# A change to a kernel

A Trainium2 kernel in raw Bass. Each change is traced through the code before it is run; then its result is given, and at the end why.

## The inputs

From the reference program:

~~~python
D_MODEL = 1024
BATCH = 1
SEQ = 512
DEPTH = 2
DEC_BATCH = 8
DEC_SEQ = 1
PAST_LEN = 512
PAGE_SIZE = 128
N_SB_LAYERS = (DEPTH + 1) // 2
N_RET_LAYERS = DEPTH // 2
SB_HEADS = 8
SB_HEAD_DIM = 64
SB_WIDTH = SB_HEADS * SB_HEAD_DIM
QBLOCK = 128
SB_BIAS_INIT = -6.0
POOL_WINDOWS = (2, 4, 8, 16)
POOL_GROUP = 128
POOL_WIDTH = len(POOL_WINDOWS) * POOL_GROUP
POOL_BUF = max(POOL_WINDOWS) - 1
EVEN_IN = 3 * SB_WIDTH + POOL_WIDTH
EVEN_MIX = SB_WIDTH + POOL_WIDTH
RET_HEADS = 4
RET_QK_DIM = 256
RET_V_DIM = 512
RET_QK_WIDTH = RET_HEADS * RET_QK_DIM
RET_V_WIDTH = RET_HEADS * RET_V_DIM
ODD_IN = 2 * RET_QK_WIDTH + 2 * RET_V_WIDTH
RET_CHUNK = 128
ROPE_BASE = 10000.0
D_FF = 2816
N_SUB = 3
NORM_EPS = 1e-6
kernel_name = 'hybrid_stickbreak_pool_retention_step'
_drawn_inputs = setup_inputs
def setup_inputs(seed: int = 0) -> dict:
    key = jax.random.key(seed)
    ks = jax.random.split(key, 22)
    f32 = jnp.float32
    n_pages = PAST_LEN // PAGE_SIZE
    n_used = DEC_BATCH * n_pages
    n_phys = n_used + max(1, n_used // 4)
    nrm = lambda k, shape, s: jax.random.normal(k, shape, f32) * s
    page_table = jax.random.permutation(ks[8], n_phys)[:n_used].reshape(DEC_BATCH, n_pages).astype(jnp.int32)
    return {
        'x_prompt': nrm(ks[0], (BATCH, SEQ, D_MODEL), 1.0),
        'x_sample': nrm(ks[1], (DEC_BATCH, DEC_SEQ, D_MODEL), 1.0),
        'c_prompt': nrm(ks[2], (BATCH, D_MODEL), 1.0),
        'c_sample': nrm(ks[3], (DEC_BATCH, D_MODEL), 1.0),
        'cache_k': nrm(ks[4], (N_SB_LAYERS, n_phys, PAGE_SIZE, SB_HEADS, SB_HEAD_DIM), 1.0),
        'cache_v': nrm(ks[5], (N_SB_LAYERS, n_phys, PAGE_SIZE, SB_HEADS, SB_HEAD_DIM), 1.0),
        'state_pool': nrm(ks[6], (N_SB_LAYERS, DEC_BATCH, POOL_BUF, POOL_WIDTH), 1.0),
        'state_ret': nrm(ks[7], (N_RET_LAYERS, DEC_BATCH, RET_HEADS, RET_QK_DIM, RET_V_DIM), 0.5),
        'page_table': page_table,
        'w_ada': nrm(ks[9], (DEPTH, D_MODEL, N_SUB * 3 * D_MODEL), 0.5 * D_MODEL ** -0.5),
        'b_ada': nrm(ks[10], (DEPTH, N_SUB * 3 * D_MODEL), 0.01),
        'norm_pre': 1.0 + nrm(ks[11], (DEPTH, N_SUB, D_MODEL), 0.05),
        'norm_post': 1.0 + nrm(ks[12], (DEPTH, N_SUB, D_MODEL), 0.05),
        'ffn_w_in': nrm(ks[13], (DEPTH, 2, D_MODEL, 2 * D_FF), D_MODEL ** -0.5),
        'ffn_w_out': nrm(ks[14], (DEPTH, 2, D_FF, D_MODEL), D_FF ** -0.5),
        'w_in_even': nrm(ks[15], (N_SB_LAYERS, D_MODEL, EVEN_IN), D_MODEL ** -0.5),
        'sb_bias': SB_BIAS_INIT + nrm(ks[21], (N_SB_LAYERS, SB_HEADS), 0.1),
        'pool_w': nrm(ks[16], (N_SB_LAYERS, len(POOL_WINDOWS), POOL_GROUP, POOL_GROUP), POOL_GROUP ** -0.5),
        'pool_scale': 1.0 + nrm(ks[17], (N_SB_LAYERS, POOL_WIDTH), 0.1),
        'w_out_even': nrm(ks[18], (N_SB_LAYERS, EVEN_MIX, D_MODEL), EVEN_MIX ** -0.5),
        'w_in_odd': nrm(ks[19], (N_RET_LAYERS, D_MODEL, ODD_IN), D_MODEL ** -0.5),
        'w_out_odd': nrm(ks[20], (N_RET_LAYERS, RET_V_WIDTH, D_MODEL), RET_V_WIDTH ** -0.5),
    }
def setup_inputs(seed=0):
    import zlib
    import numpy as np
    out = dict(_drawn_inputs(seed))
    spreads = {}
    factors = {'sb_bias': 8.0}
    for name, (base, spread) in spreads.items():
        noise = np.random.default_rng([zlib.crc32(name.encode()), seed]).standard_normal(out[name].shape)
        drawn = base * np.exp(spread * noise) if base else spread * noise
        out[name] = __import__('jax').numpy.asarray(drawn.astype(out[name].dtype))
    for name, factor in factors.items():
        out[name] = (out[name] * factor).astype(out[name].dtype)
    return out
~~~

## The kernel

This version passes the check below. Parts that the changes do not touch are left out, as marked.

~~~python
from contextlib import ExitStack
import concourse.bass as bass
from concourse import mybir
F32 = mybir.dt.float32
F32R = mybir.dt.float32r
I32 = mybir.dt.int32
ACT = mybir.ActivationFunctionType
ALU = mybir.AluOpType
AX = mybir.AxisListType
P = 128
DM = 1024
SEQ = 512
NS = 8
KC = DM // P
HP = SEQ // 2
HS = NS // 2
HT = HP + HS
FF = 2816
FC = FF // P
NB = 1 + NS
HEADS = 8
HD = 64
PAST = 512
PAGES = PAST // P
PHYS = 40
WINDOWS = (2, 4, 8, 16)
BUF = 15
RH = 4
# ... lines 29 to 31 left out
W8 = 8 * P
W11 = 11 * P
PLAN = [("in0", 2 * FC, W8), ("out0", 16, W11), ("evin", 16, W8), ("evout", 8, W8),
        ("in1", 2 * FC, W8), ("out1", 16, W11), ("in2", 2 * FC, W8), ("out2", 16, W11),
        ("odin", 48, W8), ("odout", 16, W8), ("in3", 2 * FC, W8), ("out3", 16, W11)]
BASE, WIDTH = {}, []
for _name, _n, _w in PLAN:
    BASE[_name] = len(WIDTH)
# ... lines 40 to 47 stand in the diff
                 w_in, w_out, w_even, w_evout, w_odd, w_odout, bias_b, pool_w, pool_s, rope_c, rope_s, decay,
                 gammas, pool_r, y_t, k_t, v_t, pool_p, pool_n, ret_p, ret_n):
    with ExitStack() as ctx:
        def sem(name):
            return ctx.enter_context(nc.semaphore(name))
        top = [nc.sbuf_base + (-nc.sbuf_base) % 64]
        def at(name, shape, offset, dt=F32):
            return nc.alloc_sbuf_tensor_at(name, [P] + shape, dt, offset=offset)
# ... lines 56 to 64 left out
        X = sb("X", [KC, 2, HT])
# ... lines 66 to 70 left out
        G_at = top[0]
# ... lines 72 to 77 stand in the diff
        AW = sb("AW", [2, W8])
        MOD = sb("MOD", [CHUNKS, NB])
        CS = sb("CS", [KC, NB])
        SA1 = sb("SA1", [CHUNKS])
        SA2 = sb("SA2", [CHUNKS])
        ONES = sb("ONES", [P])
        ACC = sb("ACC", [2, HT])
        sq_at = top[0]
        SQ = sb("SQ", [2, 2, HT])
# ... lines 87 to 93 left out
        SR = sb("SR", [2, RV])
# ... lines 95 to 105 left out
        KV = at("KV", [2, PAGES, 4 * P], g); g += size([2, PAGES, 4 * P])
# ... lines 107 to 110 left out
        UP = at("UP", [4, 16 + SEQ], g); g += size([4, 16 + SEQ])
# ... lines 112 to 117 left out
        PT = at("PT", [NS * PAGES], g, I32); g += size([32])
# ... lines 119 to 128 left out
        UA = at("UA", [4, 16 + SEQ], hi_at)
        UB = at("UB", [4, 16 + SEQ], hi_at + size([4, 16 + SEQ]))
# ... lines 131 to 160 left out
        STATE = [SR[:, 0, :], SR[:, 1, :], SR2[:, 0, :], SR2[:, 1, :]]
        PS = [ctx.enter_context(nc.psum_tensor(f"PS{i}", [P, 2, 512], F32)) for i in range(4)]
        ST = PS[2]
        ADAP = PS[3]
# ... lines 165 to 170 stand in the diff
        hi_done = sem("hi_done"); lo_done = sem("lo_done"); unit_done = sem("unit_done")
        ada_mm = sem("ada_mm"); ada_evac = sem("ada_evac")
        gate_evac = sem("gate_evac"); up_evac = sem("up_evac"); gh_done = sem("gh_done"); gl_done = sem("gl_done")
        y_act = sem("y_act"); y_dve = sem("y_dve"); acc_step = sem("acc_step")
        sum_done = sem("sum_done"); var_ok = sem("var_ok"); ln_ok = sem("ln_ok"); exp_ok = sem("exp_ok")
# ... lines 176 to 178 left out
        h_ready = sem("h_ready")
# ... lines 180 to 182 left out
        ev_act = sem("ev_act"); ev_dve = sem("ev_dve"); ev_in = sem("ev_in"); ev_zero = sem("ev_zero")
        qb_ready = sem("qb_ready")
        kv_in = [sem("kv_in0"), sem("kv_in1")]; kv_used = sem("kv_used")
# ... lines 186 to 191 left out
        o_done = sem("o_done"); o_evac = sem("o_evac"); pv_done = sem("pv_done"); os_ready = sem("os_ready")
# ... lines 193 to 237 stand in the diff
                pe.wait_ge(kv_in[b % 2], 64 * (b // 2 + 1))
                for p in range(PAGES):
                    for t in range(4):
                        c = p * 64 + b * HEADS + 2 * t
                        last = nc.tensor.matmul(PS[2][:, 0, c:c + 2], KV[:, b % 2, p, t * P:(t + 1) * P],
                                                QB[:, t, b, :], start=True, stop=True)
                last.then_inc(kv_used, 1)
            def values_past(b):
                n = NS + b
                pe.wait_ge(kv_in[n % 2], 64 * (n // 2 + 1))
                for t in range(4):
                    for p in range(PAGES):
                        c = p * 64 + b * HEADS + 2 * t
                        last = nc.tensor.matmul(PS[3][:, 1, 64 + b * 8 + 2 * t:66 + b * 8 + 2 * t],
                                                KV[:, n % 2, p, t * P:(t + 1) * P], ZN[:, 2, c:c + 2],
                                                start=(p == 0), stop=(p == PAGES - 1))
                last.then_inc(kv_used, 1)
            for i in range(16):
                pe.wait_ge(lo_done, EV + i + 3)
# ... lines 257 to 265 stand in the diff
            pe.wait_ge(ev_act, 16)
# ... lines 267 to 284 left out
            for g in range(4):
                pe.wait_ge(vp_ready, g + 1)
                src = (UA, UB)[g % 2]
# ... lines 288 to 326 left out
            u0 = BASE["evout"]
            pe.wait_ge(ol_ready, 9)
            for n in range(8):
                pe.wait_ge(lo_done, u0 + n + 3)
                pe.wait_ge(y_act, KC + n + 1)
                pe.wait_ge(y_dve, KC + n + 1)
# ... lines 333 to 343 stand in the diff
            nc.scalar.activation(ZN[:, 1, :], ZN[:, 0, :], ACT.Abs).then_inc(zn_act, 1)
# ... lines 345 to 390 left out
            u0 = BASE["evout"]
# ... lines 392 to 396 left out
        def even_dve(dve, split_lo, evac_chunk, clear_acc, add_y):
            nc.vector.memset(UP[:, :, 0:16], 0.0)
            nc.vector.memset(QB[:], 0.0).then_inc(ev_zero, 1)
            for i in range(16):
# ... lines 401 to 403 left out
                if i == 12:
                    dve.wait_ge(ev_in, 96)
                dst = halves(QKVS[:, i, :] if i < 12 else US[:, i % 4, :, BUF])
                nc.vector.tensor_copy(dst, PS[i % 2][:, :, HP:HT]).then_inc(ev_dve, 1)
                if i == 3:
                    dve.wait_ge(ev_dve, 4)
# ... lines 410 to 418 stand in the diff
            for i in range(4):
# ... lines 420 to 423 left out
            for g in range(4):
                d = 1 << g
                src, dst = (UP, UA, UB, UA)[g], (UA, UB, UA, UB)[g]
# ... lines 427 to 429 left out
                nc.vector.tensor_tensor(dst[:, g:4, lo:528], src[:, g:4, lo:528], src[:, g:4, lo - d:528 - d],
                                        ALU.add).then_inc(pool_step, 1)
# ... lines 432 to 480 left out
            dve.wait_ge(kv_used, 2 * NS)
            for r in range(2):
                src = PS[3][r * HD:(r + 1) * HD, 1, 64:128].rearrange("p (b t r) -> p t b r", b=NS, r=2)
# ... lines 484 to 489 left out
            u0 = BASE["evout"]
# ... lines 491 to 494 left out
        def even_pool(pool):
            def mask(h, ready, done):
                pool.wait_ge(ready, h + 1)
                for j in range(4):
                    m = SP[:, h % 2, OFF[j]:OFF[j] + P]
# ... lines 500 to 510 stand in the diff
                             (v_t[:, 4 * SEQ:4 * SEQ + 32], QKVS[:, 8:12, :]),
                             (pool_p, UP[:, :, SEQ + 1:SEQ + 16]), (pool_n, US[:, :, :, 1:16])):
                pool.dma_start(dst, src).then_inc(out_done, 16)
# ... lines 514 to 516 left out
            for h in range(HEADS):
# ... lines 518 to 523 stand in the diff
        vs_done = sem("vs_done"); vs_ready = sem("vs_ready"); vr_done = sem("vr_done"); vr_evac = sem("vr_evac")
        st_in = [sem(f"st_in{i}") for i in range(4)]
        st_out = [sem(f"st_out{i}") for i in range(4)]
# ... lines 527 to 531 left out
        ogh_ready = sem("ogh_ready"); ogl_ready = sem("ogl_ready"); xs_step = sem("xs_step"); sel_ok = sem("sel_ok")
# ... lines 533 to 568 stand in the diff
                    u = head_unit(h, i)
# ... lines 570 to 572 left out
                    elif i in (3, 5):
                        pe.wait_ge(rot, 2 * h + i // 2)
                    elif i > 5:
                        pe.wait_ge(vg_evac, 8 * h + i - 5)
# ... lines 577 to 584 stand in the diff
                        pe.wait_ge(rot, 2 * h + 2)
# ... lines 586 to 656 left out
            u0 = BASE["odout"]
            for n in range(8):
                for half in range(2):
                    pe.wait_ge(lo_done, u0 + 2 * n + half + 3)
                    if half == 0:
                        pe.wait_ge(y_act, 4 * KC + n + 1)
# ... lines 663 to 674 stand in the diff
                            nc.scalar.activation(VFO[:, i - 4], PS[i % 2][:, :, 0:HT], ACT.Copy).then_inc(vg_evac, 1)
                        else:
                            nc.scalar.activation(SGO[:, i - 8], PS[i % 2][:, :, 0:HT], ACT.Silu).then_inc(vg_evac, 1)
                            for k in range(4):
                                n = 16 * h + 4 * (i - 8) + k
                                act.wait_ge(cross_done, n + 1)
                                nc.scalar.activation(STATE[n % 4], STATE[n % 4], ACT.Copy,
                                                     scale=gamma).then_inc(st_decay, 1)
                for e in range(4):
                    act.wait_ge(ret_o, 4 * h + e + 1)
                    nc.scalar.activation(OO[:, e, :, 0:HP], halves(PS[e // 2][:, e % 2, 0:SEQ]),
                                         ACT.Copy).then_inc(oo_act, 1)
                for d in range(2):
                    act.wait_ge(rp_done, 2 * h + d + 1)
                    nc.scalar.activation(RP[:, d, :], PS[2][:, d, :], ACT.Copy).then_inc(rp_evac, 1)
                for e in range(4):
                    act.wait_ge(oo_cent, 4 * h + e + 1)
                    if e >= 2:
                        act.wait_ge(osq_used, 4 * h + e - 1)
                    nc.scalar.activation(TR[:, e % 2], OO[:, e], ACT.Square).then_inc(osq, 1)
                rsqrt(counts["r"]); counts["r"] += 1
            for c in range(16):
                act.wait_ge(o32_ready, 16)
                act.wait_ge(rp_out, 32 * RH)
                nc.scalar.activation(OGH[:, c], O32[:, c], ACT.Copy).then_inc(ogh_ready, 1)
            u0 = BASE["odout"]
            for n in range(8):
                for half in range(2):
                    u = u0 + 2 * n + half + 2
                    split_hi(u - u % 2, u % 2, width(u))
                evac_y(n, n % 2, 4, u0 + 2 * n + 1)
        def odd_dve(dve, split_lo, evac_chunk, clear_acc, add_y, refine, counts):
# ... lines 707 to 732 left out
            for h in range(RH):
                gamma = 1.0 - 2.0 ** (-5 - h)
                for i in range(12):
                    u = head_unit(h, i) + 2
                    split_lo(u - u % 2, u % 2, width(u))
                    if i < 4:
                        if h + i == 0:
# ... lines 740 to 742 left out
                            for b in range(NS):
                                last = nc.vector.tensor_scalar(SEL[0:NS, b, :], ONES[0:NS, :], IDENT[0:NS, b:b + 1],
                                                               None, ALU.mult)
                            last.then_inc(sel_ok, 1)
                        dve.wait_ge(unit_done, u - 1)
                        turn(i // 2, h, i)
# ... lines 749 to 756 stand in the diff
                        dve.wait_ge(kt_done, 4 * h + t + 1)
                        nc.vector.tensor_scalar(KT[:, t, :], PS[2][:, 0, 0:2 * P], KDEC[:, h, t:t + 1], None,
                                                ALU.mult).then_inc(kt_evac, 1)
# ... lines 760 to 765 left out
                    if i >= 8:
# ... lines 767 to 769 left out
                        for k in range(4):
# ... lines 771 to 774 left out
                            nc.vector.scalar_tensor_tensor(STATE[n % 4], PS[2][:, 1, :], KRS[:, d, b:b + 1],
                                                           STATE[n % 4], ALU.mult, ALU.add).then_inc(st_new, 1)
# ... lines 777 to 801 left out
                for e in range(4):
                    nc.vector.scalar_tensor_tensor(OO[:, e], PS[2][:, :, 0:HT], -1.0 / RV, OO[:, e], ALU.mult,
                                                   ALU.add).then_inc(oo_cent, 1)
                r = counts["r"]; counts["r"] += 1
                dve.wait_ge(osq_used, 4 * h + 4)
                nc.vector.tensor_scalar(VAR[:], PS[2][:, :, 0:HT], 1.0 / RV, 1e-5, ALU.mult, ALU.add).then_inc(var_ok, 1)
                refine(r)
                for e in range(4):
                    nc.vector.tensor_tensor(OO[:, e], OO[:, e], RS[:], ALU.mult).then_inc(oo_norm, 1)
                dve.wait_ge(oo_norm, 4 * h + 4)
                for e in range(4):
                    nc.vector.tensor_tensor(O32[:, 4 * h + e], OO[:, e], SGO[:, e], ALU.mult).then_inc(o32_ready, 1)
# ... lines 814 to 818 left out
            u0 = BASE["odout"]
            for n in range(8):
                for half in range(2):
                    u = u0 + 2 * n + half + 2
                    split_lo(u - u % 2, u % 2, width(u))
# ... lines 824 to 833 stand in the diff
# ... lines 834 to 843 left out
        def _(sp):
            def load_unit(name, i, s):
                src, first = unit_src[name]
                w = WIDTH[BASE[name]]
                row = src[first + i + s]
# ... lines 849 to 874 stand in the diff
            sp.dma_start(CS[:], c_t).then_inc(c_in, 16)
# ... lines 876 to 892 stand in the diff
                sp.wait_ge(q, 256)
# ... lines 894 to 906 stand in the diff
                        pe.wait_ge(per_chunk[0], per_chunk[1] + k + 1)
                    for t, (w, x) in enumerate(((WH, xh), (WH, xl), (WL, xh))):
                        for half in range(2):
                            last = nc.tensor.matmul(
                                PS[pair][:, half, 0:HT], w[:, s, k * P:(k + 1) * P], x[:, k0 + k, half, :],
# ... lines 912 to 919 stand in the diff
                        j = 2 * i + s
                        u = u0 + 2 * j
                        wait_h = (h_ready, KC * sub) if first and s == 0 else None
                        pe.wait_ge(lo_done, u + 3)
                        pe.wait_ge(gate_evac, FC * f + j + 1)
                        products(0, 0, HH, HL, 0, KC, True, True, wait_h)
                        pe.wait_ge(lo_done, u + 4)
                        pe.wait_ge(up_evac, FC * f + j + 2)
# ... lines 928 to 942 stand in the diff
# ... lines 943 to 945 left out
# ... lines 946 to 969 stand in the diff
            even_pe(pe, products, chunk)
# ... lines 971 to 980 left out
        def _(act):
            def split_hi(i, s, w):
                if w:
                    act.wait_ge(unit_done, i + s - 1)
                    act.wait_ge(raw_in[s], 8 * i + 16)
                    nc.scalar.activation(WH[:, s, 0:w], RAW[:, s, 0:w], ACT.Copy).then_inc(hi_done, 1)
            def first_units():
                for s in range(2):
                    act.wait_ge(raw_in[s], 16)
                    nc.scalar.activation(WH[:, s, 0:W8], RAW[:, s, 0:W8], ACT.Copy).then_inc(hi_done, 1)
            def evac_y(n, pair, sub, u):
                act.wait_ge(acc_step, 9 * sub + n + 1)
                act.wait_ge(unit_done, u + 1)
                act.wait_ge(const_ok, 1)
# ... lines 995 to 1016 stand in the diff
                    for s in range(2):
                        n = 2 * i + s
                        u = o0 + 2 * n
                        split_hi(u + 2, 0, widths[2 * s])
# ... lines 1021 to 1026 left out
            def rsqrt(r):
# ... lines 1028 to 1031 left out
            def boundary(b, counts):
                if b > 0:
                    rsqrt(counts["r"]); counts["r"] += 1
                if b < 6:
                    for c in range(KC):
# ... lines 1037 to 1040 left out
                        if b == 0 and c == 0:
                            act.wait_ge(x_in, 16)
                        nc.scalar.activation(SQ[:, c % 2], X[:, c], ACT.Square).then_inc(sq_ready, 1)
                    rsqrt(counts["r"]); counts["r"] += 1
                    if b == 0:
                        act.wait_ge(ada_evac, 16 + 2)
                    for c in range(KC):
                        act.wait_ge(t_ready, KC * b + c + 1)
                        nc.scalar.activation(Y[:, c, :, 0:HP], Y[:, c, :, 0:HP], ACT.Identity,
                                             bias=MOD[:, 24 * b + c, 0:1],
                                             scale=MOD[:, 24 * b + 8 + c, 0:1]).then_inc(h32_ready, 1)
# ... lines 1052 to 1055 left out
            counts = {"r": 0}
            act.wait_ge(c_in, 16)
            nc.scalar.activation(CS[:], CS[:], ACT.Silu).then_inc(silu_c, 1)
            first_units()
# ... lines 1060 to 1072 stand in the diff
        @block.vector
        def _(dve):
# ... lines 1075 to 1079 left out
            def evac_chunk(i, s, bank=None):
                dve.wait_ge(ada_mm, i + s + 3)
                nc.vector.tensor_scalar(MOD[:, i + s, :], ADAP[:, s if bank is None else bank, 0:NB], SA1[:, bass.ds(i + s, 1)],
                                        SA2[:, bass.ds(i + s, 1)], ALU.add, ALU.mult).then_inc(ada_evac, 1)
            def clear_acc(sub):
                if sub:
                    dve.wait_ge(sum_done, sub)
                nc.vector.memset(ACC[:], 0.0).then_inc(acc_step, 1)
            def add_y(n, pair, sub):
                dve.wait_ge(y_act, KC * sub + n + 3)
                nc.vector.tensor_tensor(
                    Y[:, n, :, HP:HT], PS[pair][:, :, HP:HT],
                    MOD[:, 24 * sub + 16 + n, 1:NB].rearrange("p (a b) -> p a b", a=2),
                    ALU.mult).then_inc(y_dve, 1)
# ... lines 1094 to 1101 stand in the diff
                        j = 2 * i + s
                        u = u0 + 2 * j
                        split_lo(u + 2, 0, widths[2 * s])
                        split_lo(u + 2, 1, widths[2 * s + 1])
                        dve.wait_ge(gate_evac, FC * f + j + 2)
                        dve.wait_ge(unit_done, u + 2)
                        nc.vector.tensor_tensor(G32[:, s], SG[:, s], PS[1][:, :, 0:HT],
                                                ALU.mult).then_inc(up_evac, 1)
                        if ada:
                            evac_chunk(c0 + 2 * i, s)
# ... lines 1112 to 1127 stand in the diff
                        n = 2 * i + s
                        u = o0 + 2 * n
                        split_lo(u + 2, 0, widths[2 * s])
                        split_lo(u + 2, 1, widths[2 * s + 1])
# ... lines 1132 to 1136 left out
            def variance(r, src, scale, eps):
                nc.vector.tensor_scalar(VAR[:], src, scale, eps, ALU.mult, ALU.add).then_inc(var_ok, 1)
            def refine(r):
                dve.wait_ge(exp_ok, r + 1)
                nc.vector.scalar_tensor_tensor(NT[:], RS[:], -0.5, VAR[:], ALU.mult, ALU.mult).then_inc(newton, 1)
                dve.wait_ge(newton, 3 * r + 1)
                nc.vector.tensor_tensor(NT[:], NT[:], RS[:], ALU.mult).then_inc(newton, 1)
                dve.wait_ge(newton, 3 * r + 2)
                nc.vector.scalar_tensor_tensor(RS[:], NT[:], 1.5, RS[:], ALU.add, ALU.mult).then_inc(newton, 1)
                dve.wait_ge(newton, 3 * r + 3)
            def boundary(b, counts):
# ... lines 1148 to 1159 left out
                if b < 6:
# ... lines 1161 to 1164 left out
                    if b == 0:
                        dve.wait_ge(x_in, 16)
                    for c in range(KC):
                        nc.vector.tensor_tensor(Y[:, c], X[:, c], RS[:], ALU.mult).then_inc(t_ready, 1)
# ... lines 1169 to 1175 left out
                    for half in range(2):
                        cols = slice(1 + HS * half, 1 + HS * (half + 1))
                        ys = Y[:, :, half, HP:HT]
                        last = nc.vector.tensor_tensor(ys, ys, MOD[:, 24 * b:24 * b + 8, cols], ALU.add)
                    last.then_inc(samp, 1)
                    dve.wait_ge(samp, 2 * b + 2)
                    for c in range(KC):
# ... lines 1183 to 1188 stand in the diff
            dve.sem_inc(ada_evac, 2)
# ... lines 1190 to 1211 left out
            counts = {"r": 0}
# ... lines 1213 to 1326 left out
~~~

## The check

Each version is built for the chip and then run in the instruction-level simulator with its race detector on. The run must end, and the outputs must be finite and agree with the reference within bounds. A version can fail by a data race, a semaphore race, a deadlock, NaN or inf, wrong values, a read of memory that it has not written, or a refusal by the build. The simulator fills memory that was never written with NaN and refuses most reads of bytes that still belong to an earlier tile. The race detector takes semaphore waits and drains, with what follows from them, as order. Queue order serves between TensorE's matmuls and transposes, except in the row-tile case below; on another engine it does not order a compute instruction's write after an earlier compute instruction's read, whatever the distance. It also counts as data races, when nothing orders them, two engines on one PSUM bank and 32-partition quadrant, reads included; two matmuls from different row tiles of one tiling mode into one bank and quadrant; and two Pool instructions in which different Q7 cores both read or both write the same 16 partitions, the cores being counted from each operand's start partition. A wait on an engine's compute instruction covers its earlier compute instructions. Most reads of SBUF or PSUM bytes last written under another tensor's name are refused, padding included.

## Change 1, to the kernel above

~~~diff
--- before.py
+++ after.py
@@ -40,8 +40,11 @@
     WIDTH += [_w] * _n
 UNITS = len(WIDTH)
 SUB = {"out0": 0, "evout": 1, "out1": 2, "out2": 3, "odout": 4, "out3": 5}
-ADA = {"in0": 16, "evin": 40, "in1": 64, "in2": 88, "odin": 112, "in3": 136}
 CHUNKS = 2 * 9 * KC
+AT_NORM = [12, 12, 12, 12, 12, 8, 0]
+HALF_NORM = 6
+IN_PHASE = 12
+ADA = {"in0": 28, "evin": 52, "in1": 76, "in2": 100, "odin": 124}
 def width(u):
     return WIDTH[u] if u < UNITS else 0
 def decoder_step(nc, x_t, c_t, k_pages, v_pages, pool_past, ret_past, table, w_ada, b_ada, g_pre, g_post,
@@ -72,6 +75,7 @@
         GH = sb("GH", [FC, 2, HT], F32R)
         GL = sb("GL", [FC, 2, HT], F32R)
         G_end = top[0]
+        AFIRST = at("AFIRST", [16, W8], G_at)
         RAW = sb("RAW", [2, W11])
         WH = sb("WH", [2, W11], F32R)
         WL = sb("WL", [2, W11], F32R)
@@ -165,6 +169,7 @@
         x_in = sem("x_in"); c_in = sem("c_in"); tab_in = sem("tab_in")
         raw_in = [sem("raw_in0"), sem("raw_in1")]
         ada_in = [sem("ada_in0"), sem("ada_in1")]
+        first_in = [sem(f"first_in{q}") for q in range(4)]
         const_ok = sem("const_ok")
         silu_c = sem("silu_c")
         sa_ok = sem("sa_ok")
@@ -193,45 +198,18 @@
         oh_ready = sem("oh_ready"); ol_ready = sem("ol_ready")
         ident_ok = sem("ident_ok")
         EV = BASE["evin"]
-        def even_sp(sp, load_unit, load_ada):
-            def pages(n):
-                b = n % NS
-                pool = k_pages if n < NS else v_pages
-                if n >= 2:
-                    sp.wait_ge(kv_used, n - 1)
-                for p in range(PAGES):
-                    sp.dma_start(KV[:, n % 2, p, :], pool[bass.ds(page[b * PAGES + p], 1)].rearrange(
-                        "o p n -> (o p) n")).then_inc(kv_in[n % 2], 16)
+        def even_sp(sp, load_unit, load_norm_chunks):
             load_unit("evin", 0, 0)
             load_unit("evin", 0, 1)
+            load_norm_chunks(1)
             sp.wait_ge(h_ready, KC + 1)
             for dst, src in ((PWT[:], pool_w), (RCP[:], pool_r), (PSC[:], pool_s), (BIAS[:], bias_b),
                              (US[:, :, :, 0:BUF], pool_past), (PT[0:1, :], table)):
                 sp.dma_start(dst, src).then_inc(ev_in, 16)
-            sp.wait_ge(ev_in, 96)
-            page = {}
-            for i in range(0, 16, 2):
-                if i:
-                    load_unit("evin", i, 0)
-                    load_unit("evin", i, 1)
-                if 6 <= i < 14:
-                    for b in (i - 6, i - 5):
-                        for p in range(PAGES):
-                            page[b * PAGES + p] = sp.value_load(PT[0:1, b * PAGES + p:b * PAGES + p + 1],
-                                                                min_val=0, max_val=PHYS - 1)
-                        pages(b)
-                for c in range(3 * i // 2, 3 * i // 2 + 3):
-                    load_ada(ADA["evin"] + c - c % 2, c % 2)
-            load_unit("evout", 0, 0)
-            load_unit("evout", 0, 1)
-            for b in range(NS):
-                for p in range(PAGES):
-                    page[b * PAGES + p] = sp.value_load(PT[0:1, b * PAGES + p:b * PAGES + p + 1],
-                                                        min_val=0, max_val=PHYS - 1)
-                pages(NS + b)
-            for i in range(2, 8, 2):
-                load_unit("evout", i, 0)
-                load_unit("evout", i, 1)
+            for i in range(2, 16):
+                load_unit("evin", i - i % 2, i % 2)
+            for i in range(8):
+                load_unit("evout", i - i % 2, i % 2)
         def even_pe(pe, products, chunk):
             def scores_past(b):
                 pe.wait_ge(qb_ready, 1)
@@ -257,9 +235,8 @@
                 if i >= 2:
                     pe.wait_ge(ev_dve, i - 1)
                 products(i % 2, i % 2, HH, HL, 0, KC, True, True, (h_ready, KC) if i == 0 else None)
-                if i % 2:
-                    for c in range(3 * (i - 1) // 2, 3 * (i - 1) // 2 + 3):
-                        chunk(ADA["evin"] + c - c % 2, c % 2)
+                if i < IN_PHASE:
+                    chunk(ADA["evin"] + i - i % 2, i % 2)
                 if 6 <= i < 14:
                     scores_past(i - 6)
             pe.wait_ge(ident_ok, 3)
@@ -333,11 +310,13 @@
                 products(n % 2, n % 2, OH, OL, 0, KC, True, True)
         def halves(ap):
             return ap.rearrange("p (a b) -> p a b", a=2)
-        def even_act(act, split_hi, evac_y):
+        def even_act(act, split_hi, evac_y, load_chunk):
             for i in range(16):
                 u = EV + i + 2
                 split_hi(u - u % 2, u % 2, width(u))
                 act.wait_ge(unit_done, EV + i + 1)
+                if i < IN_PHASE - 1:
+                    load_chunk(ADA["evin"] + i + 1 - (i + 1) % 2, (i + 1) % 2)
                 dst = ((QP, KP, VF)[i // 4][:, i % 4, :] if i < 12 else UP[:, i % 4, 16:16 + SEQ])
                 nc.scalar.activation(halves(dst), PS[i % 2][:, :, 0:HP], ACT.Copy).then_inc(ev_act, 1)
             act.wait_ge(zn_dve, 1)
@@ -410,9 +389,8 @@
                     dve.wait_ge(ev_zero, 1)
                     nc.vector.tensor_copy(QB[0:HD, :, :, 0], QKVS[0:HD, 0:4, :])
                     nc.vector.tensor_copy(QB[HD:P, :, :, 1], QKVS[HD:P, 0:4, :]).then_inc(qb_ready, 1)
-                if i % 2:
-                    for c in range(3 * (i - 1) // 2, 3 * (i - 1) // 2 + 3):
-                        evac_chunk(ADA["evin"] + c - c % 2, c % 2)
+                if i < IN_PHASE:
+                    evac_chunk(ADA["evin"] + i - i % 2, i % 2)
             dve.wait_ge(kv_used, NS)
             nc.vector.scalar_tensor_tensor(ZN[:, 0, :], PS[2][:, 0, 0:256], HD ** -0.5, BIAS[:],
                                            ALU.mult, ALU.add).then_inc(zn_dve, 1)
@@ -500,11 +478,24 @@
                     last = nc.gpsimd.affine_select(out=m, in_=m, pattern=[[1, P]], compare_op=ALU.is_gt, fill=0.0,
                                                    base=0, channel_multiplier=-1)
                 last.then_inc(done, 1)
+            page = {}
+            def pages(n):
+                src = k_pages if n < NS else v_pages
+                if n >= 2:
+                    pool.wait_ge(kv_used, n - 1)
+                for p in range(PAGES):
+                    at_ = n % NS * PAGES + p
+                    row = pool.value_load(PT[0:1, at_:at_ + 1], min_val=0, max_val=PHYS - 1)
+                    pool.dma_start(KV[:, n % 2, p, :], src[bass.ds(row, 1)].rearrange(
+                        "o p n -> (o p) n")).then_inc(kv_in[n % 2], 16)
             pool.wait_ge(h_ready, KC + 1)
             nc.gpsimd.memset(TRI[:], 1.0).then_inc(ident_ok, 1)
             pool.wait_ge(ident_ok, 2)
             nc.gpsimd.affine_select(out=TRI[:], in_=TRI[:], pattern=[[-1, P]], compare_op=ALU.is_ge, fill=0.0,
                                     base=0, channel_multiplier=1).then_inc(ident_ok, 1)
+            pool.wait_ge(ev_in, 96)
+            for n in range(NS + 2):
+                pages(n)
             pool.wait_ge(ev_act, 16)
             pool.wait_ge(ev_dve, 16)
             for dst, src in ((k_t[:, 0:4 * SEQ], KP[:]), (k_t[:, 4 * SEQ:4 * SEQ + 32], QKVS[:, 4:8, :]),
@@ -518,6 +509,8 @@
                 if h + 1 < HEADS:
                     mask(h + 1, sp_done, sp_ok)
                 mask(h, w_done, w_ok)
+                if h + 2 < HEADS:
+                    pages(NS + h + 2)
         od_in = sem("od_in"); dec_in = sem("dec_in")
         rot = sem("rot"); turn_half = sem("turn_half"); vg_evac = sem("vg_evac")
         kt_done = sem("kt_done"); kt_evac = sem("kt_evac"); vsf_ready = sem("vsf_ready"); prd_ready = sem("prd_ready")
@@ -533,36 +526,21 @@
         OD = BASE["odin"]
         def head_unit(h, i):
             return OD + 12 * h + i
-        def odd_sp(sp, load_unit, load_ada):
-            def state_in(n):
-                if n >= 4:
-                    sp.wait_ge(st_out[n % 4], 16 * (n // 4))
-                sp.dma_start(STATE[n % 4], ret_past[n]).then_inc(st_in[n % 4], 16)
+        def odd_sp(sp, load_unit, load_norm_chunks):
             for h in range(RH):
                 for i in range(12):
-                    if i == 2 and h == 0:
+                    load_unit("odin", 12 * h + i - i % 2, i % 2)
+                    if i == 1 and h == 0:
+                        load_norm_chunks(4)
                         sp.wait_ge(h_ready, 4 * KC + 1)
                         for dst, src in ((COS[:], rope_c), (SIN[:], rope_s), (KDEC[:], gammas)):
                             sp.dma_start(dst, src).then_inc(od_in, 16)
-                    load_unit("odin", 12 * h + i - i % 2, i % 2)
                     if i == 2:
                         if h:
                             sp.wait_ge(sc_ready, 4 * h)
                         sp.dma_start(DEC[:], decay[h]).then_inc(dec_in, 16)
-                    if i % 2:
-                        c = 6 * h + i // 2
-                        load_ada(ADA["odin"] + c - c % 2, c % 2)
-                    if i > 8:
-                        for k in range(4):
-                            state_in(16 * h + 4 * (i - 9) + k)
-                    elif i == 0 and h:
-                        for k in range(4):
-                            state_in(16 * h - 4 + k)
             for i in range(16):
                 load_unit("odout", i - i % 2, i % 2)
-                if i == 0:
-                    for k in range(4):
-                        state_in(16 * RH - 4 + k)
         def odd_pe(pe, products, chunk):
             for h in range(RH):
                 for i in range(12):
@@ -577,8 +555,8 @@
                     if h and i < 2:
                         pe.wait_ge(oo_act, 4 * h)
                     products(i % 2, i % 2, HH, HL, 0, KC, True, True, (h_ready, 4 * KC) if h + i == 0 else None)
-                    if i % 2:
-                        c = 6 * h + i // 2
+                    c = 6 * h + i // 2
+                    if i % 2 and c < IN_PHASE:
                         chunk(ADA["odin"] + c - c % 2, c % 2, 0)
                     if 4 <= i < 8:
                         t = i - 4
@@ -663,12 +641,16 @@
                         pe.wait_ge(y_dve, 4 * KC + n + 1)
                     products(half, n % 2, OGH, OGL, 8 * half, 8, half == 0, half == 1,
                              (ogl_ready, 8 * half) if n == 0 else None)
-        def odd_act(act, split_hi, evac_y, rsqrt, counts):
+        def odd_act(act, split_hi, evac_y, rsqrt, counts, load_chunk):
             for h in range(RH):
                 gamma = 1.0 - 2.0 ** (-5 - h)
                 for i in range(12):
                     u = head_unit(h, i) + 2
                     split_hi(u - u % 2, u % 2, width(u))
+                    c = 6 * h + i // 2 + 1
+                    if i % 2 and c < IN_PHASE:
+                        act.wait_ge(unit_done, u - 1)
+                        load_chunk(ADA["odin"] + c - c % 2, c % 2)
                     if i >= 4:
                         act.wait_ge(unit_done, u - 1)
                         if i < 8:
@@ -749,8 +731,8 @@
                         if i == 3:
                             dve.wait_ge(rot, 2 * h + 2)
                             nc.vector.tensor_tensor(PRD[:], QRS[:], KRS[:], ALU.mult).then_inc(prd_ready, 1)
-                    if i % 2:
-                        c = 6 * h + i // 2
+                    c = 6 * h + i // 2
+                    if i % 2 and c < IN_PHASE:
                         evac_chunk(ADA["odin"] + c - c % 2, c % 2, 0)
                     if 4 <= i < 8:
                         t = i - 4
@@ -824,10 +806,18 @@
                 add_y(n, n % 2, 4)
         rot_step = sem("rot_step")
         def odd_pool(pool):
+            def state_in(n):
+                pool.dma_start(STATE[n % 4], ret_past[n]).then_inc(st_in[n % 4], 16)
+            pool.wait_ge(h_ready, 4 * KC + 1)
+            for n in range(4):
+                state_in(n)
             for h in range(RH):
                 for n in range(16 * h, 16 * h + 16):
                     pool.wait_ge(st_new, n + 1)
                     pool.dma_start(ret_n[n], STATE[n % 4]).then_inc(st_out[n % 4], 16)
+                    if n >= 1 and n + 3 < 16 * RH:
+                        pool.wait_ge(st_out[(n - 1) % 4], 16 * ((n - 1) // 4 + 1))
+                        state_in(n + 3)
                 for d in range(2):
                     pool.wait_ge(rp_evac, 2 * h + d + 1)
                     pool.dma_start(ret_p[h, d], RP[:, d, :]).then_inc(rp_out, 16)
@@ -849,26 +839,18 @@
                 u = BASE[name] + i
                 sp.wait_ge(lo_done, u + s + 1)
                 sp.dma_start(RAW[:, s, 0:w], row).then_inc(raw_in[s], 16)
-            def load_ada(i, s):
-                sp.wait_ge(ada_mm, i + s + 1)
-                sp.dma_start(AW[:, s, :], w_ada[i + s]).then_inc(ada_in[s], 16)
-            def load_ffn(f):
-                name, c0 = f"in{f}", ADA[f"in{f}"]
-                with_ada = 11 if f < 3 else 4
-                def body(i, ada):
-                    for s in range(2):
-                        load_unit(name, 4 * i + 2 * s, 0)
-                        load_unit(name, 4 * i + 2 * s, 1)
-                        if ada:
-                            load_ada(c0 + 2 * i, s)
-                with sp.Fori(0, with_ada) as i:
-                    body(i, True)
-                if with_ada < 11:
-                    with sp.Fori(with_ada, 11) as i:
-                        body(i, False)
-                else:
-                    load_ada(c0 + 22, 0)
-                    load_ada(c0 + 22, 1)
+            def load_norm_chunks(b):
+                c0 = 16 + 24 * b
+                for c in range(c0, c0 + AT_NORM[b] + (b < 5)):
+                    sp.wait_ge(ada_mm, c + 1)
+                    sp.dma_start(AW[:, c % 2, :], w_ada[c]).then_inc(ada_in[c % 2], 16)
+            def load_ffn(f, b):
+                load_unit(f"in{f}", 0, 0)
+                load_unit(f"in{f}", 0, 1)
+                load_norm_chunks(b)
+                with sp.Fori(1, FC) as j:
+                    load_unit(f"in{f}", 2 * j, 0)
+                    load_unit(f"in{f}", 2 * j, 1)
                 with sp.Fori(0, 8) as i:
                     for s in range(2):
                         load_unit(f"out{f}", 2 * i, s)
@@ -876,17 +858,16 @@
             sp.dma_start(SA1[:], b_ada).then_inc(tab_in, 16)
             sp.dma_start(GAIN[:, 0:48], g_pre).then_inc(tab_in, 16)
             sp.dma_start(GAIN[:, 48:96], g_post).then_inc(tab_in, 16)
-            for c in range(0, 16, 2):
-                for s in range(2):
-                    load_ada(c, s)
-                if c == 0:
-                    sp.dma_start(X[:], x_t).then_inc(x_in, 16)
-            load_ffn(0)
-            even_sp(sp, load_unit, load_ada)
-            load_ffn(1)
-            load_ffn(2)
-            odd_sp(sp, load_unit, load_ada)
-            load_ffn(3)
+            sp.dma_start(X[:], x_t).then_inc(x_in, 16)
+            for q in range(4):
+                sp.dma_start(AFIRST[:, 4 * q:4 * q + 4, :],
+                             w_ada[4 * q:4 * q + 4].rearrange("c p n -> p c n")).then_inc(first_in[q], 16)
+            load_ffn(0, 0)
+            even_sp(sp, load_unit, load_norm_chunks)
+            load_ffn(1, 2)
+            load_ffn(2, 3)
+            odd_sp(sp, load_unit, load_norm_chunks)
+            load_ffn(3, 5)
             sp.wait_ge(out_done, 96)
             sp.wait_ge(rp_out, 32 * RH)
             for q in st_out:
@@ -894,13 +875,22 @@
             sp.wait_ge(y_out, 16 * KC)
         @block.tensor
         def _(pe):
-            def chunk(i, s, bank=None):
-                pe.wait_ge(ada_in[s], 8 * i + 16)
-                pe.wait_ge(ada_evac, i + s + 1 if bank is None else i + s + 2)
+            def chunk_products(out, w):
                 for k in range(KC):
-                    last = nc.tensor.matmul(ADAP[:, s if bank is None else bank, 0:NB], AW[:, s, k * P:(k + 1) * P], CS[:, k, :],
+                    last = nc.tensor.matmul(out, w[:, k * P:(k + 1) * P], CS[:, k, :],
                                             start=(k == 0), stop=(k == KC - 1))
                 last.then_inc(ada_mm, 1)
+            def chunk(i, s, bank=None):
+                pe.wait_ge(ada_in[s], 8 * (i - 16) + 16)
+                pe.wait_ge(ada_evac, i + s + 1 if bank is None else i + s + 2)
+                chunk_products(ADAP[:, s if bank is None else bank, 0:NB], AW[:, s, :])
+            def norm_chunks(b, first, end):
+                for k in range(first, min(end, AT_NORM[b])):
+                    c = 16 + 24 * b + k
+                    pe.wait_ge(ada_in[c % 2], 16 * (c // 2 - 7))
+                    if k < 2:
+                        pe.wait_ge(ada_evac, 16 + 24 * b + 2)
+                    chunk_products(ADAP[:, k % 2, 16 * (k // 2):16 * (k // 2) + NB], AW[:, c % 2, :])
             def products(s, pair, xh, xl, k0, n, first, last_k, per_chunk=None):
                 for k in range(n):
                     if per_chunk is not None:
@@ -912,8 +902,7 @@
                                 start=(first and k == 0 and t == 0), stop=(last_k and k == n - 1 and t == 2))
                 last.then_inc(unit_done, 1)
             def ffn(f):
-                u0, o0, c0 = BASE[f"in{f}"], BASE[f"out{f}"], ADA[f"in{f}"]
-                with_ada = 11 if f < 3 else 4
+                u0, o0, c0 = BASE[f"in{f}"], BASE[f"out{f}"], ADA.get(f"in{f}")
                 sub = SUB[f"out{f}"]
                 def body(i, ada, first):
                     for s in range(2):
@@ -928,15 +917,12 @@
                         products(1, 1, HH, HL, 0, KC, True, True)
                         if ada:
                             chunk(c0 + 2 * i, s)
-                body(0, True, True)
-                with pe.Fori(1, with_ada) as i:
-                    body(i, True, False)
-                if with_ada < 11:
-                    with pe.Fori(with_ada, 11) as i:
-                        body(i, False, False)
-                else:
-                    chunk(c0 + 22, 0)
-                    chunk(c0 + 22, 1)
+                body(0, f < 3, True)
+                if f < 3:
+                    with pe.Fori(1, IN_PHASE // 2) as i:
+                        body(i, True, False)
+                with pe.Fori(IN_PHASE // 2 if f < 3 else 1, 11) as i:
+                    body(i, False, False)
                 pe.wait_ge(gl_done, FC * (f + 1))
                 with pe.Fori(0, 4) as i:
                     for s in range(2):
@@ -946,24 +932,27 @@
                         for half in range(2):
                             pe.wait_ge(lo_done, o0 + 4 * i + 2 * s + half + 3)
                             products(half, s, GH, GL, 11 * half, 11, half == 0, half == 1)
-            def sum_squares(value, src, start, stop):
+            def sum_squares(src, start, stop):
                 for half in range(2):
                     last = nc.tensor.matmul(ST[:, half, 0:HT], ONES[:], src[:, half, :], start=start, stop=stop)
                 return last
             def boundary(b):
                 if b > 0:
                     pe.wait_ge(acc_step, 9 * b)
-                    sum_squares(None, ACC[:], True, True).then_inc(sum_done, 1)
+                    sum_squares(ACC[:], True, True).then_inc(sum_done, 1)
+                norm_chunks(b, 0, HALF_NORM)
                 if b < 6:
                     for c in range(KC):
                         pe.wait_ge(sq_ready, KC * b + c + 1)
-                        last = sum_squares(None, SQ[:, c % 2], c == 0, c == KC - 1)
+                        last = sum_squares(SQ[:, c % 2], c == 0, c == KC - 1)
                         last.then_inc(sq_used, 1)
+                norm_chunks(b, HALF_NORM, AT_NORM[b])
             pe.wait_ge(silu_c, 1)
             pe.wait_ge(const_ok, 1)
-            for c in range(0, 16, 2):
-                for s in range(2):
-                    chunk(c, s)
+            for c in range(16):
+                pe.wait_ge(first_in[c // 4], 16)
+                pe.wait_ge(ada_evac, c + 1)
+                chunk_products(ADAP[:, c % 2, 0:NB], AFIRST[:, c, :])
             boundary(0)
             ffn(0)
             boundary(1)
@@ -995,22 +984,31 @@
                 nc.scalar.activation(SQ[:, pair], PS[pair][:, :, 0:HT], ACT.Square)
                 nc.scalar.activation(Y[:, n, :, 0:HP], PS[pair][:, :, 0:HP], ACT.Copy,
                                      scale=MOD[:, 24 * sub + 16 + n, 0:1]).then_inc(y_act, 1)
+            def load_chunk(i, s):
+                act.dma_start(AW[:, s, :], w_ada[i + s]).then_inc(ada_in[s], 16)
             def ffn(f):
                 u0, o0 = BASE[f"in{f}"], BASE[f"out{f}"]
                 sub = SUB[f"out{f}"]
-                def body(i, widths):
+                c0 = ADA.get(f"in{f}")
+                def body(i, widths, loads=(False, False)):
                     for s in range(2):
                         j = 2 * i + s
                         u = u0 + 2 * j
                         split_hi(u + 2, 0, widths[2 * s])
                         act.wait_ge(up_evac, FC * f + j + 1)
                         act.wait_ge(unit_done, u + 1)
+                        if loads[s]:
+                            load_chunk(c0 + 2 * i + 2 * s, 1 - s)
                         nc.scalar.activation(SG[:, s], PS[0][:, :, 0:HT], ACT.Silu).then_inc(gate_evac, 1)
                         split_hi(u + 2, 1, widths[2 * s + 1])
                         act.wait_ge(up_evac, FC * f + j + 3)
                         act.wait_ge(const_ok, 1)
                         nc.scalar.activation(GH[:, j], G32[:, s], ACT.Copy).then_inc(gh_done, 1)
-                with act.Fori(0, 10) as i:
+                if f < 3:
+                    with act.Fori(0, IN_PHASE // 2 - 1) as i:
+                        body(i, [W8] * 4, (True, True))
+                    body(IN_PHASE // 2 - 1, [W8] * 4, (True, False))
+                with act.Fori(IN_PHASE // 2 if f < 3 else 0, 10) as i:
                     body(i, [W8] * 4)
                 body(10, [W8, W8, W11, W11])
                 def body_out(i, widths):
@@ -1060,13 +1058,13 @@
             boundary(0, counts)
             ffn(0)
             boundary(1, counts)
-            even_act(act, split_hi, evac_y)
+            even_act(act, split_hi, evac_y, load_chunk)
             boundary(2, counts)
             ffn(1)
             boundary(3, counts)
             ffn(2)
             boundary(4, counts)
-            odd_act(act, split_hi, evac_y, rsqrt, counts)
+            odd_act(act, split_hi, evac_y, rsqrt, counts, load_chunk)
             boundary(5, counts)
             ffn(3)
             boundary(6, counts)
@@ -1094,8 +1092,7 @@
                 dve.wait_ge(acc_step, 9 * sub + n + 1)
                 nc.vector.tensor_tensor(ACC[:], ACC[:], SQ[:, pair], ALU.add).then_inc(acc_step, 1)
             def ffn(f):
-                u0, o0, c0 = BASE[f"in{f}"], BASE[f"out{f}"], ADA[f"in{f}"]
-                with_ada = 11 if f < 3 else 4
+                u0, o0, c0 = BASE[f"in{f}"], BASE[f"out{f}"], ADA.get(f"in{f}")
                 sub = SUB[f"out{f}"]
                 def body(i, widths, ada):
                     for s in range(2):
@@ -1112,16 +1109,12 @@
                         dve.wait_ge(gh_done, FC * f + j + 1)
                         nc.vector.tensor_tensor(GL[:, j], G32[:, s], GH[:, j].bitcast(F32),
                                                 ALU.subtract).then_inc(gl_done, 1)
-                n_ada = 10 if f < 3 else 4
-                with dve.Fori(0, n_ada) as i:
-                    body(i, [W8] * 4, True)
-                if n_ada < 10:
-                    with dve.Fori(n_ada, 10) as i:
-                        body(i, [W8] * 4, False)
-                body(10, [W8, W8, W11, W11], f < 3)
                 if f < 3:
-                    evac_chunk(c0 + 22, 0)
-                    evac_chunk(c0 + 22, 1)
+                    with dve.Fori(0, IN_PHASE // 2) as i:
+                        body(i, [W8] * 4, True)
+                with dve.Fori(IN_PHASE // 2 if f < 3 else 0, 10) as i:
+                    body(i, [W8] * 4, False)
+                body(10, [W8, W8, W11, W11], False)
                 clear_acc(sub)
                 def body_out(i, widths):
                     for s in range(2):
@@ -1183,6 +1176,12 @@
                         dve.wait_ge(hh_ready, KC * b + c + 1)
                         nc.vector.tensor_tensor(HL[:, c], Y[:, c], HH[:, c].bitcast(F32),
                                                 ALU.subtract).then_inc(h_ready, 1)
+                    for k in range(AT_NORM[b]):
+                        c = 16 + 24 * b + k
+                        dve.wait_ge(ada_mm, c + 3)
+                        nc.vector.tensor_scalar(MOD[:, c, :], ADAP[:, k % 2, 16 * (k // 2):16 * (k // 2) + NB],
+                                                SA1[:, c:c + 1], SA2[:, c:c + 1], ALU.add,
+                                                ALU.mult).then_inc(ada_evac, 1)
             nc.vector.memset(ONES[:], 1.0).then_inc(const_ok, 1)
             dve.sem_inc(lo_done, 2)
             dve.sem_inc(ada_mm, 2)
~~~

### Trace

1. Hunks in order.
- Constants: `AT_NORM` is 12 for b=0..4, 8 for b=5 and 0 for b=6. `IN_PHASE = 12`. `ADA` is renumbered to 28, 52, 76, 100, 124.
- `AFIRST` [16, W8] is placed at `G_at`, and four `first_in` semaphores are added.
- Even phase: SP loses the page loads and per-unit chunk loads. PE and DVE take one chunk per unit for i<12. ACT issues `load_chunk`. Pool issues `pages`.
- Odd phase: one chunk per odd unit for c<12, ACT loads, and `state_in` moves to Pool.
- SP: `load_norm_chunks(b)` is added, `load_ffn` is reshaped, and the first 16 chunks arrive in four DMAs.
- PE: `norm_chunks` writes ADAP (PS[3], two banks). `boundary` calls it in two halves, and the ffn loops are split at 6.
- ACT: ffn loads chunks for its next step. DVE: ffn loops are split, and `boundary` evacuates `AT_NORM[b]` chunks at its end.

2. Chunk coverage. Numbers 0..15 are first. b=0 takes 16..27 and in0 28..39. b=1 takes 40..51 and evin 52..63. b=2 takes 64..75 and in1 76..87. b=3 takes 88..99 and in2 100..111. b=4 takes 112..123 and odin 124..135. b=5 takes 136..143. The sum is 144 = CHUNKS, each once.

3. AFIRST space and lifetime. It takes 16*1024*4 = 65,536 bytes. GH plus GL take 2*22*2*260*4 = 91,520 bytes, so it stays inside that region. First writer: the four DMAs, waited by `pe.wait_ge(first_in[c // 4], 16)`. The first GH write follows unit_done of in0 units. Those matmuls are behind the AFIRST matmuls on PE, and a wait on PE covers earlier ones. No overlap arises there.

4. Are the `ada_in` counts consistent? Chunk 16 waits 16*(8-7)=16, the first slot-0 load. Chunk 27 waits 16*(13-7)=96, the sixth slot-1 load (17,19,..,27). Chunk 28 waits 8*12+16=112, the seventh slot-0 load. Chunk 143 waits 16*64=1024, and slot 1 has 64 loads from 17 to 143. The counts agree.

5. Can an ACT load overwrite a live AW slot? In ffn it loads c0+2i+2s+(1-s) = c0+j+1 into slot 1-s. The slot's former user is chunk c0+j-1. ACT has waited `unit_done, u + 1`, and PE issues that chunk before unit u. For j=0 the former user is chunk c0-1, issued in `boundary`. The last trip j=10 loads c0+11, and `(True, False)` stops there. SP loads only c0 itself (12+1 chunks), after `ada_mm, c + 1`, meaning chunk c-2 is done. For SP chunk 40: ada_mm>=41 means chunks 0..38 are done, 38 being the slot's last user. Two issuers share each `ada_in`, but every new load follows the matmul that waited on the previous one.
Even phase: ACT loads 52+i+1 after unit_done EV+i+1, which covers chunk 52+i-1. Odd phase: with i odd, it waits unit_done u-1 for that unit, while chunk c-1 had been issued behind an earlier odd unit. These are safe.

6. Does SP block forever in `load_norm_chunks(0)`? Chunk 28 needs ada_mm 29, so chunk 26 must be done. PE reaches it in the second half of boundary(0), needing sq_ready, X and loads 22..26. X and both in0 first units are requested beforehand, so SP is released.

7. ADAP use during a boundary. PE writes `ADAP[:, k % 2, 16 * (k // 2):...+NB]`. Even k go to one bank at columns 0,16,..,80, and odd k to the other. The only evacuation wait is `if k < 2: pe.wait_ge(ada_evac, 16 + 24 * b + 2)`. For b=0 this is 18, meaning chunks 0..15 were evacuated before k=0. The columns of different k are disjoint, and each group completes before the next starts, so the values stand. What orders DVE's reads against later writes to the same bank?

8. DVE runs `dve.wait_ge(ada_mm, c + 3)` then reads ADAP. The semaphore starts at 2, so for b=0, k=0 the wait is 19, which chunk 16 alone satisfies. Chunks k=0..5 are before the square sums on PE. DVE's norm depends on those sums, so k=0..5 are ordered before the reads. Chunks k=6..11 are issued by `norm_chunks(b, HALF_NORM, AT_NORM[b])` after the last `sum_squares`. They wait only for ada_in. Their loads wait ada_mm, a PE count, never ada_evac.

9. Could another edge put k=6 (chunk 22) before the read of k=0? DVE's path is variance, refine, t_ready, ACT's hh_ready, then HL. It needs PE through the last square sum, not the chunks behind it. Some DVE boundary lines are left out, but they are unchanged. In the old code every chunk up to 15+24b was the last before boundary b, so an unchanged wait there could not demand chunk 22 of b=0 without hanging the old version. The reverse edge would need PE waiting for ada_evac above 18, and k>=2 has no such wait.

10. So DVE's read of `ADAP[:, 0, 0:9]` and PE's write of `ADAP[:, 0, 48:57]` are unordered, all 128 partitions in the same bank. The Trainium skill's PSUM page says collisions go by bank and quadrant, not address, and must be semaphore-guarded so. The check counts this as a data race. The pairs k=0 with k=6..10 (even), and k=1 with 7..11 (odd), are all exposed.

11. Remaining places. In-phase `chunk(28,0)` waits ada_evac 29, so chunk 26 is evacuated; 27 is in the other bank. The odd form waits for one more, with a single bank. For f=3, `ADA.get` gives None and it is never used. `pages(NS + 2)` on Pool waits kv_used 9, which needs values_past(0); where PE calls it is left out. `state_in` on Pool reuses a slot after its st_out wait. Whether SR2's early fill meets another tensor's bytes depends on unseen allocation lines. Both lie later than boundary(0).

12. Ranking. The bank overlap of step 10 occurs already at boundary(0), and the missing order holds on every schedule. The unseen Pool questions come later and are only possible. Nothing printed suggests a build refusal. The forecast is a data race on ADAP's PSUM banks between DVE's evacuation and PE's second half of norm chunks.

Verdict before the run: it fails with a data race (chance of passing: 5 in 100).

### Result

The version failed with a data race.

~~~text
PsumBankConflict: PSUM bank conflict (core 0): DVE READ(PS3) and the earlier PE WRITE(PS3) both use PSUM bank 6, partitions 0-31, and nothing orders them: the earlier instruction is PE instruction #232 and engine DVE is only synchronized with PE instructions through #192.
Prior Instruction I-1015 :  PE Matmult out=[dt.float32@PS3_set+80:[[1024, 128], [1, 9]]] in=[dt.float32@CS_61_set+63:[[72, 128], [1, 9]], dt.float32@AW_59_set+896:[[2048, 128], [1, 128]]] start_tensor_calc=False stop_tensor_calc=True tile_size=(128, 128) tile_position=(0, 0)  update:S[ada_mm]++1
Current Instruction I-14035 : DVE TensorScalarPtr wait:S[ada_mm]>=19 out=[dt.float32@MOD_60_set+144:[[1296, 128], [1, 9]]] in=[dt.float32@PS3_set:[[1024, 128], [1, 9]], dt.float32@SA1_62_set+16:[[144, 128], [1, 1]], dt.float32@SA2_63_set+16:[[144, 128], [1, 1]]] op0=AluOpType.add reverse0=False op1=AluOpType.mult reverse1=False apply_transpose=False is_tensor_scalar_addr=False is_scalar_tensor_tensor=False is_tensor_tensor_scan=False negate_second_output=False  update:S[ada_evac]++1
~~~

## Trying a fix

Steps 8 to 10 found this fault. The DVE read waits only `ada_mm` 19, chunk 16, and is synchronized through PE #192. PE #232 writes `PS3_set+80`, k=10, chunk 26, in bank 6. Every boundary evacuation must wait for the whole batch of norm chunks.

~~~diff
--- before.py
+++ after.py
@@ -1179,5 +1179,5 @@
                     for k in range(AT_NORM[b]):
                         c = 16 + 24 * b + k
-                        dve.wait_ge(ada_mm, c + 3)
+                        dve.wait_ge(ada_mm, 18 + 24 * b + AT_NORM[b])
                         nc.vector.tensor_scalar(MOD[:, c, :], ADAP[:, k % 2, 16 * (k // 2):16 * (k // 2) + NB],
                                                 SA1[:, c:c + 1], SA2[:, c:c + 1], ALU.add,
~~~

The count is 2 + 16 + 24b + AT_NORM[b]: 30 at boundary 0 and 146 at boundary 5, both reachable. It orders DVE after all norm chunks on both banks. PE needs no boundary evacuation until chunk 28, whose wait for 29 covers chunk 26 on its bank; so no cycle appears. Boundary 6 has no such wait. What remains is a hidden fault in the moved page or state loads, whose surrounding lines are partly left out. Chance of passing: 76 in 100.

The patched version passed the check.

The run confirms that waiting for the batch removes the fault, in the simulator only, since the patched version was not run on a chip. It cures the fault. "Every boundary evacuation must wait for the whole batch" is too strong: an even-bank read at boundary 0 needs chunks through 26, count 29, while the patch waits for 30. The overlap of evacuation with later norm chunks in the same bank was the fault itself; what the patch orders beyond that is the even-bank reads after the last chunk, which writes the other bank. The printed in-phase waits show no further place to mend.

## Why change 1 failed

The deciding rule is the Trainium skill's PSUM page: engines are kept apart by bank and quadrant, not by address. Before the change, `chunk` alternated two banks, or kept to bank 0 of `ADAP` in the odd phase, and waited for `ada_evac` before it wrote a bank again. In `norm_chunks` only `if k < 2` keeps such a wait. By that page, a PE write meeting a VectorE read in one bank and quadrant raises a collision and mostly corrupts the read, so a chip is exposed whenever they overlap (not run).

The trace in hindsight. The forecast was right, by the right cause. Steps 7, 8 and 10 decided it, and one of the pairs that step 10 lists is the pair in the message.

Step 5 slips at "chunk c-1 had been issued behind an earlier odd unit" if c is the chunk that ACT loads. With ACT's `c = 6 * h + i // 2 + 1`, chunk c-1 follows the same unit i. The slot's former user is c-2, behind the earlier odd unit, or chunk 123 inside boundary 4 for the first load, so the load is still safe.

Step 11 left open the `values_past` call, on left-out lines, and SR2's first fill, whose allocation lines are left out. The patched version keeps those lines and passes, so neither is a fault under this check.

To carry over. When several matmul groups are packed into one PSUM bank at disjoint columns and evacuated in a batch, check that each read is ordered against every matmul into that bank and quadrant: either the read waits for the matmul, or the matmul waits for the read. A wait for only the group being read leaves later groups free to collide.
